# A change to a kernel

A Trainium2 kernel in raw Bass. Each change is traced through the code before it is run; then its result is given, and at the end why.

## The inputs

From the reference program:

~~~python
D_MODEL = 1024
BATCH = 1
SEQ = 512
DEPTH = 2
HEAD_DIM = 64
N_HEADS_A = D_MODEL // (2 * HEAD_DIM)
N_KV_GROUPS = 2
HEADS_PER_GROUP = N_HEADS_A // N_KV_GROUPS
A_WIDTH = N_HEADS_A * HEAD_DIM
KV_WIDTH = N_KV_GROUPS * HEAD_DIM
ROPE_DIM = HEAD_DIM // 4
ROPE_THETA = 500000.0
CMP_BLOCK = 32
CMP_STRIDE = 16
CMP_HIDDEN = 2 * HEAD_DIM
SEL_BLOCK = 64
SEL_TOPK = 16
WINDOW = 512
Q_CHUNK = 128
N_BRANCH = 3
CONV_WIDTH = 3
B_WIDTH = D_MODEL - A_WIDTH
P_IN = A_WIDTH + 6 * KV_WIDTH + N_BRANCH * N_HEADS_A + 3 * B_WIDTH
POOL_WINDOWS = (2, 4, 8, 16)
POOL_GROUP = D_MODEL // len(POOL_WINDOWS)
D_FF = 2816
N_EVEN = (DEPTH + 1) // 2
N_ODD = DEPTH // 2
EPS = 1e-6
NEG = -1e30
kernel_name = 'hybrid_nsa_shortconv_pool_macaron'
_drawn_inputs = setup_inputs
def setup_inputs(seed: int = 0) -> dict:
    key = jax.random.key(seed)
    ks = jax.random.split(key, 20)
    f32 = jnp.float32
    def nrm(k, shape, fan_in):
        return jax.random.normal(k, shape, f32) * (fan_in ** -0.5)
    def gain(k, shape):
        return 1.0 + 0.02 * jax.random.normal(k, shape, f32)
    x = jax.random.normal(ks[0], (BATCH, SEQ, D_MODEL), f32)
    positions = jnp.broadcast_to(jnp.arange(SEQ, dtype=jnp.int32), (BATCH, SEQ))
    return {
        'x': x,
        'positions': positions,
        'ffn_norm': gain(ks[1], (DEPTH, 2, D_MODEL)),
        'ffn_w_gate': nrm(ks[2], (DEPTH, 2, D_MODEL, D_FF), D_MODEL),
        'ffn_w_up': nrm(ks[3], (DEPTH, 2, D_MODEL, D_FF), D_MODEL),
        'ffn_w_down': nrm(ks[4], (DEPTH, 2, D_FF, D_MODEL), D_FF),
        'mix_norm': gain(ks[5], (DEPTH, D_MODEL)),
        'hyb_w_in': nrm(ks[6], (N_EVEN, D_MODEL, P_IN), D_MODEL),
        'hyb_q_norm': gain(ks[7], (N_EVEN, HEAD_DIM)),
        'hyb_k_norm': gain(ks[8], (N_EVEN, N_BRANCH, HEAD_DIM)),
        'hyb_cmp_pos': 0.02 * jax.random.normal(ks[9], (N_EVEN, 2, CMP_BLOCK, HEAD_DIM), f32),
        'hyb_cmp_w1': nrm(ks[10], (N_EVEN, 2, CMP_BLOCK * HEAD_DIM, CMP_HIDDEN), CMP_BLOCK * HEAD_DIM),
        'hyb_cmp_w2': nrm(ks[11], (N_EVEN, 2, CMP_HIDDEN, HEAD_DIM), CMP_HIDDEN),
        'hyb_conv_w': nrm(ks[12], (N_EVEN, CONV_WIDTH, B_WIDTH), CONV_WIDTH),
        'hyb_w_out': nrm(ks[13], (N_EVEN, A_WIDTH + B_WIDTH, D_MODEL), A_WIDTH + B_WIDTH),
        'pool_w': nrm(ks[14], (N_ODD, len(POOL_WINDOWS), POOL_GROUP, POOL_GROUP), POOL_GROUP),
        'pool_scale': 0.5 + 0.05 * jax.random.normal(ks[15], (N_ODD, D_MODEL), f32),
    }
def setup_inputs(seed=0):
    import zlib
    import numpy as np
    out = dict(_drawn_inputs(seed))
    spreads = {}
    factors = {'ffn_norm': 3.444,
     'hyb_q_norm': 8.0,
     'hyb_k_norm': 8.0,
     'hyb_cmp_pos': 8.0,
     'pool_scale': 8.0}
    for name, (base, spread) in spreads.items():
        noise = np.random.default_rng([zlib.crc32(name.encode()), seed]).standard_normal(out[name].shape)
        drawn = base * np.exp(spread * noise) if base else spread * noise
        out[name] = jnp.asarray(drawn.astype(out[name].dtype))
    for name, factor in factors.items():
        out[name] = (out[name] * factor).astype(out[name].dtype)
    return out
~~~

## The kernel

This version passes the check below. Parts that the changes do not touch are left out, as marked.

~~~python
from contextlib import ExitStack
import numpy as np
import concourse.bass as bass
from concourse import mybir
F32 = mybir.dt.float32
F32R = mybir.dt.float32r
BF16 = mybir.dt.bfloat16
I32 = mybir.dt.int32
ALU = mybir.AluOpType
ACT = mybir.ActivationFunctionType
AX_X = mybir.AxisListType.X
P = 128
T = 512
D = 1024
KD = D // P
F = 2816
KF = F // P
KH2 = KF // 2
DH = 64
HEADS = 8
NQ = 4
NC = 31
NCP = 32
EPS = 1e-6
NEG = -1e30
TE = T + 16
# ... lines 27 to 31 left out
U_FFN = {0: 0}
U_MIX = U_FFN[0] + 2 * KF + 2 * KD
U_W1 = U_MIX + 7
U_LOOP = U_W1 + 4
# ... lines 36 to 58 stand in the diff
def tile_order(version):
    return [*range(LATE, KD - 1), *range(LATE), KD - 1] if version == 2 else [*range(KD)]
STATS = ["x0", "x1", "ks", "kw", "q0", "q1", "q2", "kc", "q3", "x2", "x3", "x4", "x5"]
AUX = ["gains", "rows", "pos", "rot_ks", "rot_kw", "t_vs", "t_vw", "t_gates", "rot_q0", "rot_q1", "rot_q2", "w2", "rot_kc",
       "t_vc", "rot_q3"]
LAST_P = 24
OUT_AFTER = ((0, 1), (2, 3), (4, 5), (6, 7))
OUT_PARTS = ((0, 2), (2, 4), (4, 6), (6, 7), (7, 8))
R_FFN, R_MIX, R_PSC, R_CONV, R_QN, R_KN, R_POS, N_ROWS = 0, 32, 48, 56, 68, 69, 72, 104
C_ID, C_ONE, C_BLK, C_ROT, C_MASK = 0, 128, 256, 384, 512
# ... lines 69 to 78 stand in the diff
    c[:, C_BLK:C_BLK + P] = (r[:, None] // DH == r[None, :] // DH)
    for d in range(P):
# ... lines 81 to 86 left out
    c[:, C_MASK:C_MASK + P] = np.where(r[None, :] > r[:, None], NEG, 0.0)
    n = np.arange(NCP)
    for q in range(NQ):
# ... lines 90 to 99 stand in the diff
    for bits in (9, 20):
        part = np.floor(rest * 2.0 ** bits) / 2.0 ** bits
# ... lines 102 to 110 left out
def build(nc, A, out):
    with ExitStack() as ctx:
        def sb(name, shape, dt=F32, where=ctx):
            return where.enter_context(nc.sbuf_tensor(name, shape, dt))
        def sem(name):
            return ctx.enter_context(nc.semaphore(name))
        consts = sb("consts", [P, N_CONST])
        ident_b = sb("ident_b", [P, P], BF16)
        ones_r = sb("ones_r", [P, P], F32R)
        mask_b = sb("mask_b", [P, P + NQ * NCP], BF16)
        cols = sb("cols", [P, N_ROWS])
        x_t = sb("x_t", [P, KD * T])
        with ExitStack() as before_output:
            xg_hi = sb("xg_hi", [P, KD * T], F32R, before_output)
        out_rows = sb("out_rows", [P, NQ, D])
        xg_lo = sb("xg_lo", [P, KD * T], F32R)
        raw = sb("raw", [P, 4, KH2 * P])
        w_hi = sb("w_hi", [P, 2, KH2 * P], F32R)
        w_lo = sb("w_lo", [P, 2, KH2 * P], F32R)
# ... lines 130 to 133 left out
        work2, sq, ss, ms = (scratch[:, i, :] for i in range(4))
        rstd = sb("rstd", [P, T])
        cos_t = sb("cos_t", [P, TE])
        sin_t = sb("sin_t", [P, TE])
# ... lines 138 to 144 stand in the diff
            x_in = sb("x_in", [P, NQ, D], F32, once)
            rows = sb("rows", [N_ROWS, P], F32, once)
            pos_i = sb("pos_i", [1, T], I32, once)
            pos_f = sb("pos_f", [1, T], F32, once)
        with ExitStack() as ffn_ctx:
            act_hi = sb("act_hi", [P, KF * T], F32R, ffn_ctx)
            act_lo = sb("act_lo", [P, KF * T], F32R, ffn_ctx)
        with ExitStack() as mix_ctx:
# ... lines 153 to 177 left out
            gate = mb("gate", [P, 2, NQ * 24])
            small = mb("small", [P, 2, 10])
# ... lines 180 to 188 stand in the diff
        ps_aux = ctx.enter_context(nc.psum_tensor("ps_aux", [P, T], F32))
        raw_landed = [sem(f"raw_landed{i}") for i in range(4)]
# ... lines 191 to 200 left out
        lo_ready = sem("lo_ready")
        unit_done = sem("unit_done")
# ... lines 203 to 205 left out
        x_ready = sem("x_ready")
        xg_hi_ready = sem("xg_hi_ready")
        xg_lo_ready = sem("xg_lo_ready")
        sq_ready = sem("sq_ready")
        ss_step = sem("ss_step")
        ss_hi_ready = sem("ss_hi_ready")
        ss_lo_ready = sem("ss_lo_ready")
        stat_done = sem("stat_done")
        ms_ready = sem("ms_ready")
        root_ready = sem("root_ready")
# ... lines 216 to 220 left out
        act_lo_ready = sem("act_lo_ready")
# ... lines 222 to 226 left out
        pair_step = sem("pair_step")
# ... lines 228 to 234 stand in the diff
        turn_ready = sem("turn_ready")
# ... lines 236 to 279 left out
        pt_lo_ready = sem("pt_lo_ready")
# ... lines 281 to 289 stand in the diff
        ident = consts[:, C_ID:C_ID + P]
        ones = consts[:, C_ONE:C_ONE + P]
        block_ones = consts[:, C_BLK:C_BLK + P]
        rot = consts[:, C_ROT:C_ROT + P]
        freq = consts[:, C_FREQ:C_FREQ + 1]
        def tile_of(tensor, d):
            return tensor[:, bass.ds(d * T, T)]
# ... lines 297 to 299 left out
        def square_of(d):
            return scratch[:, 1 - d % 2, :]
        def head_tiles(name):
            return STATS.index(name) - STATS.index("ks") + 1
        def turned_parts(slot_):
            if slot_:
                return pt_b[:, 0, :], pt_b[:, 1, :]
            return xg_hi[:, 4 * T:8 * T], xg_lo[:, 4 * T:8 * T]
        def prob_of(s):
            if s % 4 < 2:
                return prob[:, s % 4, :]
# ... lines 311 to 332 stand in the diff
            def load_x(h):
                for q in range(NQ):
                    sp.dma_start(x_in[:, q, h * T:(h + 1) * T],
                                 A["x"][0, q * P:(q + 1) * P, h * T:(h + 1) * T]).then_inc(x_landed[NQ * h + q], 16)
            def load(n, i, *parts):
                at_least(sp, lo_ready, n - 3 + 4 * i)
                for dst, src in parts:
                    sp.dma_start(dst, src).then_inc(raw_landed[n % 4], 16)
            def slot(n, blocks=KD):
                return raw[:, n % 4, 0:blocks * P].rearrange("p (k f) -> p k f", f=P)
            def blocks_of(w):
                return w.rearrange("(k p) f -> p k f", p=P)
# ... lines 345 to 354 left out
            def load_vectors():
# ... lines 356 to 362 left out
                sp.dma_start(rows[R_POS:N_ROWS, :], A["hyb_cmp_pos"].rearrange("l c (j e) d -> (l c j) (e d)", e=2)).then_inc(rows_landed, 16)
                sp.dma_start(pos_i[:, :], A["positions"]).then_inc(pos_landed, 16)
                for g in range(2):
                    sp.dma_start(w2_raw[:, :, g, :], A["hyb_cmp_w2"][0].rearrange("c h d -> h c d")).then_inc(w2_landed, 16)
            def load_ffn(ffn):
# ... lines 368 to 373 left out
                else:
# ... lines 375 to 382 stand in the diff
                load(U_MIX + u, 0, (slot(U_MIX + u), blocks_of(w_in[:, col:col + P])))
            for u in range(4):
                w1 = A["hyb_cmp_w1"][0, u // 2][(u % 2) * KD * P:(u % 2 + 1) * KD * P, :]
# ... lines 386 to 395 left out
            for d in range(KD):
                n = U_OUT + d
                w = w_out[:, d * P:(d + 1) * P]
                load(n, 0, *((slot(n)[g * DH:(g + 1) * DH, 0:4, :],
# ... lines 400 to 409 stand in the diff
                sp.dma_start(out[0, :, first * P:end * P].rearrange("(q p) f -> p q f", p=P),
                             out_rows[:, :, first * P:end * P]).then_inc(out_stored, 16)
            sp.wait_ge(out_stored, 16 * len(OUT_PARTS))
        @block.tensor
        def _(pe):
            mm = nc.tensor.matmul
            def three(bank, hi, lo, x_hi, x_lo, first, last, **kw):
                mm(bank, hi, x_hi, start=first, stop=False, **kw)
                mm(bank, hi, x_lo, start=False, stop=False, **kw)
                return mm(bank, lo, x_hi, start=False, stop=last, **kw)
            def stat(index, weights, source, cols_=T):
# ... lines 421 to 427 stand in the diff
            def first_unit():
                for place, k in enumerate(FIRST_ORDER):
# ... lines 430 to 444 left out
            def unit(n, i, bank, x_hi, x_lo, k0=0, first=True, last=True, version=None, midway=None):
                pe.wait_ge(lo_ready, n + 1 + 4 * i)
                order = range(BLOCKS[n]) if version is None else tile_order(version)
                for place, k in enumerate(order):
                    if midway and place == midway[0]:
                        midway[1]()
                    if version is not None:
                        pe.wait_ge(xg_lo_ready, KD * XG_OF[version] + place + 1)
                    last_mm = three(bank, w_hi[:, n % 2, k * P:(k + 1) * P], w_lo[:, n % 2, k * P:(k + 1) * P],
                                    tile_of(x_hi, k0 + k), tile_of(x_lo, k0 + k),
                                    first and place == 0, last and place == BLOCKS[n] - 1)
                last_mm.then_inc(unit_done, 1)
            def up(ffn, version, i, peeled):
                for u in range(4):
# ... lines 459 to 461 left out
                    if peeled and version == 0:
                        if u == 0:
                            first_unit()
# ... lines 465 to 472 stand in the diff
                            turn_rows()
                        if u == 3:
                            pe.wait_ge(aux_free, AUX.index("pos"))
                            pe.wait_ge(pos_ready, 1)
                            mm(ps_aux[:, :], ones[0:1, :], pos_f[0:1, :], start=True, stop=True).then_inc(aux_done, 1)
            def spread_rstd():
                pe.wait_ge(const_landed, 16)
                pe.wait_ge(diag_ready, 1)
                for q in range(NQ):
                    last_mm = mm(ps_stat[:, q * P:(q + 1) * P], ones, work2[:, q * P:(q + 1) * P], start=True, stop=True)
                last_mm.then_inc(stat_done, 1)
# ... lines 484 to 487 left out
            def down(ffn, version_out, i, leaving=False):
                for u in range(4):
                    n, d, h = U_FFN[ffn] + 2 * KF + u, 2 * i + u // 2, u % 2
                    if h == 0:
                        pe.wait_ge(x_ready, KD * version_out + d - 1)
                    pe.wait_ge(act_lo_ready, KF * ffn + (h + 1) * KH2)
                    unit(n, i, ps_y[:, u // 2, :], act_hi, act_lo, k0=h * KH2, first=(h == 0), last=(h == 1))
                    if leaving:
                        for o in OUT_AFTER[u]:
                            leave(o)
            def leave(d):
                pe.wait_ge(x_ready, KD * 6 + d + 1)
# ... lines 500 to 504 left out
            def run_ffn(ffn, version, version_out):
# ... lines 506 to 512 stand in the diff
            pe.wait_ge(ident_landed, 16)
            pe.wait_ge(gains_landed, 16)
            nc.tensor.transpose(ps_aux[:, 0:R_MIX], rows[0:R_MIX, :], ident[0:R_MIX, 0:R_MIX]).then_inc(aux_done, 1)
            def turn_x(q, tiles):
                pe.wait_ge(x_landed[NQ * (tiles[0] // 4) + q], 16)
                for d in tiles:
                    if d == 5 and q == 0:
                        pe.wait_ge(aux_free, 1)
                    if d >= 6 and q == 0:
                        pe.wait_ge(x_ready, COPY_ORDER.index(d - 6) + 1)
# ... lines 523 to 708 left out
            def from_attention(d):
                n = U_OUT + d
                for k in range(4):
                    last_mm = three(ps_s[:, 2 + d % 2, :], w_hi[:, n % 2, k * P:(k + 1) * P],
                                    w_lo[:, n % 2, k * P:(k + 1) * P],
                                    tile_of(xg_hi, k), tile_of(xg_lo, k), False, k == 3)
                last_mm.then_inc(unit_done, 1)
# ... lines 716 to 721 left out
            for d in range(2, KD):
                from_conv(d)
# ... lines 724 to 747 stand in the diff
            def copy(dst, src):
                return nc.scalar.copy(dst, src)
            def split(n, i=0):
                at_least(act, unit_done, n - 1 + 4 * i)
                act.wait_ge(raw_landed[n % 4], landed_by(n) + 16 * DMAS[n] * i)
                copy(w_hi[:, n % 2, 0:BLOCKS[n] * P], raw[:, n % 4, 0:BLOCKS[n] * P]).then_inc(hi_ready, 1)
            def xg_high(d, gain):
                nc.scalar.activation(tile_of(xg_hi, d), tile_of(x_t, d), ACT.Copy,
                                     scale=cols[:, bass.ds(gain + d, 1)]).then_inc(xg_hi_ready, 1)
            def take_x(version, d, gain, odd=None):
                at_least(act, ss_step, KD * version + d - 1)
                act.wait_ge(x_ready, KD * version + d + 1)
                if gain is not None:
                    xg_high(d, gain)
                nc.scalar.activation(square_of(d % 2 if odd is None else odd), tile_of(x_t, d),
                                     ACT.Square).then_inc(sq_ready, 1)
            def sums_high(version):
                act.wait_ge(ss_step, KD * (version + 1))
                copy(ss_parts[:, 0, :], ss[:, :]).then_inc(ss_hi_ready, 1)
            def root(name, width, cols_=T, i=0):
                index = STATS.index(name) + i
                act.wait_ge(stat_done, index + 1)
                at_least(act, root_ready, index)
                nc.scalar.activation(ms[:, 0:cols_], ps_stat[:, 0:cols_], ACT.Sqrt, scale=1.0 / width,
                                     bias=eps_col[:, :]).then_inc(ms_ready, 1)
# ... lines 773 to 786 left out
            def down(ffn, version_out, gain, b, i, last=False):
                for u in range(4):
                    d = 2 * (b + i) + u // 2
                    n = U_FFN[ffn] + 2 * KF + 4 * b + u + 2
                    if n < U_END:
                        split(n, i)
                    if u % 2 and version_out < 6:
                        take_x(version_out, d, gain, u // 2)
            def square_tokens(h, q):
                act.wait_ge(x_landed[NQ * h + q], 16)
                at = NQ * h + q
                nc.scalar.activation(squared_tokens[at], x_in[:, q, h * T:(h + 1) * T], ACT.Square,
                                     accum_out=sums_t[:, at:at + 1]).then_inc(token_sq, 1)
            def first_high(d):
                if d == 0:
                    act.wait_ge(x_ready, 1)
                else:
                    act.wait_ge(x_turned, d + 1)
                nc.scalar.activation(tile_of(xg_hi, d), turned_banks[d] if d else tile_of(x_t, 0), ACT.Copy,
                                     scale=cols[:, R_FFN + d:R_FFN + d + 1]).then_inc(xg_hi_ready, 1)
            def first_root():
                for q in range(1, NQ):
                    square_tokens(1, q)
# ... lines 810 to 818 stand in the diff
                    first_root()
                nc.scalar.preload_act_table(ACT.Silu)
                up(ffn, 0, 0, first=True)
                with act.Fori(1, KF // 2 - 1) as i:
                    up(ffn, 0, i)
                up(ffn, KF // 2 - 1, 0)
                if ffn == 0:
# ... lines 826 to 832 stand in the diff
                copy(ident_b[:, :], ident).then_inc(consts_cast, 1)
                copy(mask_b[:, :], consts[:, C_MASK:C_CMASK + NQ * NCP]).then_inc(consts_cast, 1)
                act.wait_ge(turn_ready, 1)
                nc.scalar.activation(turns, ang, ACT.Abs).then_inc(trig_ready, 1)
                nc.scalar.activation(sin_t[:, 0:T], ang, ACT.Sin).then_inc(trig_ready, 1)
                act.wait_ge(trig_ready, 2)
                nc.scalar.activation(cos_t[:, 0:T], turns, ACT.Sin, scale=-1.0,
                                     bias=half[:, :]).then_inc(trig_ready, 1)
            act.dma_start(consts[:, 0:P], A["consts"][:, 0:P]).then_inc(ident_landed, 16)
            act.dma_start(rows[R_FFN:R_MIX, :], A["ffn_norm"].rearrange("l h (k p) -> (l h k) p", p=P)).then_inc(gains_landed, 16)
# ... lines 843 to 1023 left out
            act.wait_ge(unit_done, U_OUT + KD)
            for d in range(LATE):
                xg_high(d, R_FFN + 8)
# ... lines 1027 to 1068 stand in the diff
            tt = nc.vector.tensor_tensor
            stt = nc.vector.scalar_tensor_tensor
            ts = nc.vector.tensor_scalar
            steps = [0]
            def then(ins):
                steps[0] += 1
                ins.then_inc(dve_step, 1)
                dve.wait_ge(dve_step, steps[0])
            def split(n, i=0):
                dve.wait_ge(hi_ready, n + 1 + 4 * i)
                size = BLOCKS[n] * P
# ... lines 1080 to 1086 stand in the diff
                    at_least(dve, gained, head_tiles(name) - 1 + i)
                dve.wait_ge(ms_ready, STATS.index(name) + i + 1)
                nc.vector.reciprocal(dst, ms[:, 0:cols_]).then_inc(root_ready, 1)
            def xg_low(version, d, gain):
                place = tile_order(2).index(d) if version == 2 else d
                dve.wait_ge(xg_hi_ready, KD * XG_OF[version] + place + 1)
                stt(tile_of(xg_lo, d), tile_of(x_t, d), cols[:, bass.ds(gain + d, 1)], f32(tile_of(xg_hi, d)),
                    ALU.mult, ALU.subtract).then_inc(xg_lo_ready, 1)
# ... lines 1095 to 1123 left out
            def down(ffn, version_out, gain, b, i):
                for u in range(4):
                    n, d = U_FFN[ffn] + 2 * KF + 4 * b + u, 2 * (b + i) + u // 2
                    if n + 2 < U_END:
                        split(n + 2, i)
                    if u % 2:
                        dve.wait_ge(unit_done, n + 1 + 4 * i)
                        stt(tile_of(x_t, d), ps_y[:, u // 2, :], 0.5, tile_of(x_t, d), ALU.mult,
                            ALU.add).then_inc(x_ready, 1)
                        if gain is not None:
                            xg_low(version_out, d, gain)
                    if version_out == 6 and b:
                        for o in OUT_AFTER[u]:
                            leave(o)
# ... lines 1138 to 1144 left out
            def first_rstd():
# ... lines 1146 to 1148 left out
                tt(root_t, sums_t[:, 0:NQ], sums_t[:, NQ:2 * NQ], ALU.add).then_inc(ss_step, KD)
                dve.wait_ge(pos_landed, 16)
                nc.vector.tensor_copy(pos_f[:, :], pos_i[:, :]).then_inc(pos_ready, 1)
                dve.wait_ge(ms_ready, 1)
                nc.vector.reciprocal(rstd_t, root_t).then_inc(token_rstd, 1)
                dve.wait_ge(token_rstd, 1)
                for q in range(NQ):
                    last = ts(work2[:, q * P:(q + 1) * P], ident, rstd_t[:, q:q + 1], None, ALU.mult)
                last.then_inc(diag_ready, 1)
            def positions():
# ... lines 1159 to 1167 stand in the diff
                    first_rstd()
                up(ffn, version, 0, 0, first=True)
                if version == 0:
                    dve.wait_ge(const_landed, 16)
                    dve.wait_ge(aux_done, AUX.index("pos") + 1)
                    ts(ang, ps_aux[:, :], freq, None, ALU.mult).then_inc(aux_free, 1)
                with dve.Fori(1, KF // 2 - 1) as i:
                    up(ffn, version, 0, i)
# ... lines 1176 to 1183 stand in the diff
            copy_x(0)
            first_low(1)
# ... lines 1186 to 1193 left out
            def scaled(n, p, dst, src_rows=slice(0, P), i=0):
                dve.wait_ge(unit_done, n + 1 + 4 * i)
                bank = ps_y[:, 0, :] if p == LAST_P else ps_s[:, p % 4, :]
# ... lines 1197 to 1450 left out
            for d in range(KD):
                split(U_OUT + d + 2)
                dve.wait_ge(unit_done, U_OUT + d + 1)
                tt(tile_of(x_t, d), ps_s[:, 2 + d % 2, :], tile_of(x_t, d), ALU.add).then_inc(x_ready, 1)
                if LATE <= d < KD - 1:
                    xg_low(2, d, R_FFN + 8)
            for d in (*range(LATE), KD - 1):
# ... lines 1458 to 1506 stand in the diff
            tt = nc.gpsimd.tensor_tensor
            ts = nc.gpsimd.tensor_scalar
            steps = [0]
            def then(ins):
                steps[0] += 1
                ins.then_inc(pool_step, 1)
                pool.wait_ge(pool_step, steps[0])
            def sums(version, tiles=KD):
                for d in range(tiles):
                    pool.wait_ge(sq_ready, KD * (version - 1) + d + 1)
                    if d == 0:
                        at_least(pool, stat_done, STATS.index(f"x{version}"))
# ... lines 1519 to 1525 stand in the diff
                tt(m1[:, :], work[:, slot_, :], cos_t[:, 0:T], ALU.mult).then_inc(m1_ready, 1)
            nc.gpsimd.memset(sin_t[:, T:TE], 0.0)
            then(nc.gpsimd.memset(cos_t[:, T:TE], 0.0))
# ... lines 1529 to 1535 left out
            ts(ang, ang, 3.1415925, -3.1415925, ALU.min, ALU.max).then_inc(turn_ready, 1)
# ... lines 1537 to 1569 left out
            pool.wait_ge(unit_done, U_OUT)
            for slot_ in range(2):
                for part in turned_parts(slot_):
                    zeros = part.rearrange("p (b k h q) -> p b k h q", b=2, k=4, h=2)[:, :, 2 * slot_ + 1, 0, :]
                    last = tt(zeros, consts[:, 0:2 * P].rearrange("p (b q) -> p b q", b=2),
                              consts[:, 0:2 * P].rearrange("p (b q) -> p b q", b=2), ALU.subtract)
            last.then_inc(probs_zeroed, 1)
            with pool.Fori(0, 8) as head:
# ... lines 1578 to 1597 stand in the diff
    import concourse.bacc as bacc
# ... lines 1599 to 1608 left out
~~~

## The check

Each version is built for the chip and then run in the instruction-level simulator with its race detector on. The run must end, and the outputs must be finite and agree with the reference within bounds. A version can fail by a data race, a semaphore race, a deadlock, NaN or inf, wrong values, a read of memory that it has not written, or a refusal by the build. The simulator fills memory that was never written with NaN and refuses most reads of bytes that still belong to an earlier tile. The race detector takes semaphore waits and drains, with what follows from them, as order. Queue order serves between TensorE's matmuls and transposes, except in the row-tile case below; on another engine it does not order a compute instruction's write after an earlier compute instruction's read, whatever the distance. It also counts as data races, when nothing orders them, two engines on one PSUM bank and 32-partition quadrant, reads included; two matmuls from different row tiles of one tiling mode into one bank and quadrant; and two Pool instructions in which different Q7 cores both read or both write the same 16 partitions, the cores being counted from each operand's start partition. A wait on an engine's compute instruction covers its earlier compute instructions. Most reads of SBUF or PSUM bytes last written under another tensor's name are refused, padding included.

## Change 1, to the kernel above

~~~diff
--- before.py
+++ after.py
@@ -36,23 +36,28 @@
 U_OUT = U_LOOP + 16
 U_FFN[1] = U_OUT + KD
 U_FFN[2] = U_FFN[1] + 2 * KF + 2 * KD
-U_POOL = U_FFN[2] + 2 * KF + 2 * KD
-U_FFN[3] = U_POOL + 4
+U_TAIL = U_FFN[2] + 2 * KF + 2 * KD - 4
+U_GROUP = (U_TAIL + 2, U_TAIL + 4, U_TAIL + 6, U_TAIL + 7)
+U_FFN[3] = U_TAIL + 8
 U_END = U_FFN[3] + 2 * KF + 2 * KD
 BLOCKS = [KD] * U_END
 DMAS = [1] * U_END
 for ffn in range(4):
     for u in range(2 * KD):
         BLOCKS[U_FFN[ffn] + 2 * KF + u] = KH2
+for n in range(U_TAIL, U_FFN[3]):
+    BLOCKS[n] = 4 if n in U_GROUP else KH2
 for u in range(4):
-    BLOCKS[U_POOL + u] = 4
     DMAS[U_LOOP + 4 * u] = 2
 for u in range(KD):
     DMAS[U_OUT + u] = 3
 def landed_by(n):
     return 16 * sum(DMAS[m] for m in range(n % 4, n + 1, 4))
 XG_OF = {version: version for version in range(6)}
-POOL_ORDER = (0, 3, 1, 2)
+WINDOWS = (2, 4, 8, 16)
+BAND_AT = (0, 129, 260, 395)
+N_BAND = 538
+SUMS_OF = {1: 1, 2: 2, 3: 3, 5: 4}
 LATE = NQ
 COPY_ORDER = (0, 1, 4, 3, 2, 5, 6, 7)
 FIRST_ORDER = (1, 0, 2, 3, 4, 5, 6, 7)
@@ -69,10 +74,10 @@
 C_CMASK = 640
 C_FREQ = 768
 C_VALID = 769
-C_POOL = 770
-N_CONST = C_POOL + 64
+N_CONST = 770
+C_BAND = P
 def shape_constants():
-    c = np.zeros((P, N_CONST), np.float32)
+    c = np.zeros((P, N_CONST + 2 * N_BAND), np.float32)
     r = np.arange(P)
     c[:, C_ID:C_ID + P] = np.eye(P)
     c[:, C_ONE:C_ONE + P] = 1.0
@@ -90,10 +95,12 @@
         bad = (16 * n[None, :] + 31 > q * P + r[:, None]) | (n[None, :] >= NC)
         c[:, C_CMASK + q * NCP:C_CMASK + (q + 1) * NCP] = np.where(bad, NEG, 0.0)
     c[:, C_VALID] = r >= 31
-    c[:, C_POOL] = 0.0
-    c[:, C_POOL + 1:C_POOL + 16] = 1.0
-    for g, w in ((1, 4), (2, 8), (3, 16)):
-        c[:, C_POOL + 16 * g:C_POOL + 16 * g + 16] = w / np.minimum(np.arange(16) + 1, w)
+    for g, w in enumerate(WINDOWS):
+        later = np.arange(P - 1 + w)[None, :] - r[:, None]
+        inside = (later >= 0) & (later < w)
+        counts = np.minimum(np.arange(P - 1 + w) + 1, w)[None, :]
+        for at, many in ((0, w), (N_BAND, counts)):
+            c[:, N_CONST + at + BAND_AT[g]:N_CONST + at + BAND_AT[g] + P - 1 + w] = inside / many - (later == 0)
     return c
 def circle_parts():
     out, rest = [], 2 * np.pi
@@ -138,7 +145,7 @@
         w2_raw = sb("w2_raw", [P, 2, 2, DH])
         half = sb("half", [P, 1])
         token = sb("token", [P, 80])
-        sums_t, root_t, rstd_t = token[:, 0:8], token[:, 8:12], token[:, 12:16]
+        sums_t, root_t, rstd_t, one_col = token[:, 0:8], token[:, 8:12], token[:, 12:16], token[:, 16:17]
         ang, turns, step_ = sin_t[:, 0:T], cos_t[:, 0:T], ss[:, :]
         eps_col = sb("eps_col", [P, 1])
         with ExitStack() as once:
@@ -180,9 +187,8 @@
             small_c = mb("small_c", [P, 5, NQ])
             w2_hi, w2_lo = (q_parts[:, i, 0:2 * P].rearrange("p (c d) -> p c d", c=2) for i in range(2))
         with ExitStack() as pool_ctx:
-            h_pad = sb("h_pad", [P, KD, TE], F32, pool_ctx)
-            sums_v = [sb(f"sums_v{i}", [P, 2, TE], F32, pool_ctx) for i in range(2)]
-            sums_p = [sb(f"sums_p{i}", [P, 2, TE], F32, pool_ctx) for i in range(2)]
+            z_t = sb("z_t", [P, NQ, D], F32, pool_ctx)
+            sq_tiles = sb("sq_tiles", [P, KD, T], F32, pool_ctx)
         ps_s = ctx.enter_context(nc.psum_tensor("ps_s", [P, 4, T], F32))
         ps_y = ctx.enter_context(nc.psum_tensor("ps_y", [P, 2, T], F32))
         ps_stat = ctx.enter_context(nc.psum_tensor("ps_stat", [P, T], F32))
@@ -228,7 +234,6 @@
         odd_ready = sem("odd_ready")
         max_step = sem("max_step")
         sum_step = sem("sum_step")
-        pool_zeroed = sem("pool_zeroed")
         kc_hi_ready = sem("kc_hi_ready")
         conv_step = sem("conv_step")
         kc_ready = sem("kc_ready")
@@ -281,9 +286,12 @@
         pv_done = sem("pv_done")
         o_hi_ready = sem("o_hi_ready")
         o_lo_ready = sem("o_lo_ready")
-        y_copied = sem("y_copied")
-        z_ready = sem("z_ready")
-        less_z = sem("less_z")
+        band_landed = sem("band_landed")
+        band_zeroed = sem("band_zeroed")
+        z_done = sem("z_done")
+        z_by_act = sem("z_by_act")
+        z_by_dve = sem("z_by_dve")
+        band_done = sem("band_done")
         out_turned = sem("out_turned")
         out_copied = sem("out_copied")
         out_stored = sem("out_stored")
@@ -311,22 +319,17 @@
             return scratch[:, 2 * (s % 4) - 4:2 * (s % 4) - 2, :].rearrange("p b k -> p (b k)")
         def f32(ap):
             return ap.bitcast(F32)
-        def normed(tt, g):
-            z = h_pad[:, 2 * g:2 * g + 2, 16:TE]
-            return tt(z, z, rstd[:, :].unsqueeze(1).to_broadcast([P, 2, T]), ALU.mult)
-        def window_sum(tt, then, g, buffers):
-            src = h_pad[:, 2 * g:2 * g + 2, :]
-            for level in range(g + 1):
-                dst, back = buffers[level % 2], 1 << level
-                then(tt(dst[:, :, 16:TE], src[:, :, 16 - back:TE - back], src[:, :, 16:TE],
-                        ALU.add if g else ALU.subtract))
-                src = dst
-            then(tt(src[:, :, 16:32], src[:, :, 16:32],
-                    consts[:, C_POOL + 16 * g:C_POOL + 16 * g + 16].unsqueeze(1).to_broadcast([P, 2, 16]), ALU.mult))
-            return src
-        def x_less_z(tt, g):
-            x = x_t[:, 2 * g * T:(2 * g + 2) * T].rearrange("p (k t) -> p k t", k=2)
-            return tt(x, x, h_pad[:, 2 * g:2 * g + 2, 16:TE], ALU.subtract)
+        late_banks = [ps_stat[:, :], ps_y[:, 0, :], ps_y[:, 1, :], ps_aux[:, :]]
+        z_banks = [[ps_s[:, b, :] for b in range(NQ)], late_banks]
+        band_banks = [ps_s[:, 1, :], ps_s[:, 2, :], ps_s[:, 3, :], ps_aux[:, :], ps_stat[:, :], ps_y[:, 0, :], ps_y[:, 1, :],
+                      ps_s[:, 1, :]]
+        def band(g, b):
+            width = min(T, b * P + P - 1 + WINDOWS[g]) - b * P
+            if b:
+                return consts[:, C_BAND + BAND_AT[g]:C_BAND + BAND_AT[g] + width]
+            if g < 3:
+                return cos_t[:, BAND_AT[g]:BAND_AT[g] + width]
+            return sin_t[:, 0:width]
         block = ctx.enter_context(nc.Block())
         @block.sync
         def _(sp):
@@ -375,8 +378,25 @@
                     load_up(ffn, 0)
                 with sp.Fori(1, KF // 2) as i:
                     load_up(ffn, i)
-                with sp.Fori(0, KD // 2) as i:
+                with sp.Fori(0, KD // 2 - (ffn == 2)) as i:
                     load_down(ffn, i)
+            def load_bands():
+                sp.wait_ge(unit_done, U_OUT + KD)
+                sp.wait_ge(x_ready, 3 * KD)
+                early = N_CONST + N_BAND
+                sp.dma_start(consts[:, C_BAND:C_BAND + N_BAND], A["consts"][:, N_CONST:early]).then_inc(band_landed, 16)
+                sp.dma_start(cos_t[:, 0:BAND_AT[3]], A["consts"][:, early:early + BAND_AT[3]]).then_inc(band_landed, 16)
+                sp.dma_start(sin_t[:, 0:N_BAND - BAND_AT[3]],
+                             A["consts"][:, early + BAND_AT[3]:early + N_BAND]).then_inc(band_landed, 16)
+            def load_tail():
+                w = A["ffn_w_down"][1, 0]
+                for n in range(U_TAIL, U_FFN[3]):
+                    if n in U_GROUP:
+                        load(n, 0, (raw[:, n % 4, 0:4 * P].rearrange("p (k f) -> p k f", k=2),
+                                    blocks_of(A["pool_w"][0, U_GROUP.index(n)])))
+                    else:
+                        d, h = (KD - 2, n - U_TAIL) if n < U_TAIL + 2 else (KD - 1, (n - U_TAIL - 3) // 2)
+                        load(n, 0, (slot(n, KH2), blocks_of(w[h * KH2 * P:(h + 1) * KH2 * P, d * P:(d + 1) * P])))
             load_ffn(0)
             w_in = A["hyb_w_in"][0]
             for u, col in enumerate((COL_KS, COL_KW, COL_KC, COL_VC, COL_VS, COL_VW, COL_G)):
@@ -400,10 +420,9 @@
                               w[g * 4 * DH:(g + 1) * 4 * DH, :].rearrange("(j p) f -> p j f", p=DH)) for g in range(2)),
                      (slot(n)[:, 4:8, :], blocks_of(w[T:2 * T, :])))
             load_ffn(1)
+            load_bands()
             load_ffn(2)
-            for u, g in enumerate(POOL_ORDER):
-                n = U_POOL + u
-                load(n, 0, (raw[:, n % 4, 0:4 * P].rearrange("p (k f) -> p k f", k=2), blocks_of(A["pool_w"][0, g])))
+            load_tail()
             load_ffn(3)
             for first, end in OUT_PARTS:
                 sp.wait_ge(out_copied, end)
@@ -421,7 +440,7 @@
                 at_least(pe, ms_ready, index)
                 mm(ps_stat[:, 0:cols_], weights, source, start=True, stop=True).then_inc(stat_done, 1)
             def total_stat(version):
-                pe.wait_ge(ss_lo_ready, version)
+                pe.wait_ge(ss_lo_ready, SUMS_OF[version])
                 at_least(pe, ms_ready, STATS.index(f"x{version}"))
                 mm(ps_stat[:, :], ones_r[:, :], ss_parts[:, 0, :], start=True, stop=False)
                 mm(ps_stat[:, :], ones_r[:, :], ss_parts[:, 1, :], start=False, stop=True).then_inc(stat_done, 1)
@@ -465,8 +484,9 @@
                             continue
                         if u >= 2:
                             pe.wait_ge(x_ready, COPY_ORDER.index(4 if u == 2 else 3) + 1)
+                    stat_unit, stat_place = (2, 2) if version == 5 else (1, 4)
                     unit(n, i, ps_s[:, (u % 2) * 2 + u // 2, :], xg_hi, xg_lo, version=version if fresh else None,
-                         midway=(4, lambda: total_stat(version)) if peeled and u == 1 and version else None)
+                         midway=(stat_place, lambda: total_stat(version)) if peeled and u == stat_unit and version else None)
                     if peeled and version == 0:
                         if u == 2:
                             spread_rstd()
@@ -506,7 +526,7 @@
                 up(ffn, version, 0, True)
                 with pe.Fori(1, KF // 2) as i:
                     up(ffn, version, i, False)
-                with pe.Fori(0, KD // 2 - (ffn == 3)) as i:
+                with pe.Fori(0, KD // 2 - (ffn >= 2)) as i:
                     down(ffn, version_out, i)
                 if ffn == 3:
                     down(ffn, version_out, KD // 2 - 1, leaving=True)
@@ -724,24 +744,78 @@
                 from_attention(d)
             run_ffn(1, 2, 3)
             run_ffn(2, 3, 4)
-            banks = [ps_s[:, 0, :], ps_s[:, 1, :], ps_s[:, 2, :], ps_s[:, 3, :], ps_y[:, 0, :], ps_y[:, 1, :],
-                     ps_aux[:, :], ps_stat[:, :]]
-            for u, g in enumerate(POOL_ORDER):
-                n = U_POOL + u
-                pe.wait_ge(lo_ready, n + 1)
+            def last_down(n, d, h):
+                if h == 0:
+                    pe.wait_ge(x_ready, KD * 4 + d - 1)
+                pe.wait_ge(act_lo_ready, KF * 2 + (h + 1) * KH2)
+                unit(n, 0, ps_y[:, d % 2, :], act_hi, act_lo, k0=h * KH2, first=h == 0, last=h == 1)
+            def mix(g, b, k):
+                n, bank = U_GROUP[g], z_banks[g // 2][b][:, g % 2 * 2 * P:(g % 2 + 1) * 2 * P]
+                token_hi, token_lo = (x[:, (2 * g + k) * T + b * P:(2 * g + k) * T + (b + 1) * P] for x in (xg_hi, xg_lo))
+                w_h, w_l = (w[:, n % 2, k * 2 * P:(k + 1) * 2 * P] for w in (w_hi, w_lo))
+                mm(bank, token_hi, w_h, start=k == 0, stop=False)
+                mm(bank, token_hi, w_l, start=False, stop=False)
+                return mm(bank, token_lo, w_h, start=False, stop=k == 1)
+            def mix_group(g):
+                pe.wait_ge(lo_ready, U_GROUP[g] + 1)
                 pe.wait_ge(xg_lo_ready, KD * XG_OF[4] + 2 * g + 2)
-                if u == 2:
-                    pe.wait_ge(x_ready, KD * 5)
-                if u == 3:
-                    pe.wait_ge(ms_ready, STATS.index("x4") + 1)
-                for o in range(2):
+                for b in range(NQ):
                     for k in range(2):
-                        at = (2 * k + o) * P
-                        last_mm = three(banks[2 * u + o], w_hi[:, n % 2, at:at + P], w_lo[:, n % 2, at:at + P],
-                                        tile_of(xg_hi, 2 * g + k), tile_of(xg_lo, 2 * g + k), k == 0, k == 1)
+                        last_mm = mix(g, b, k)
                 last_mm.then_inc(unit_done, 1)
-                if u == 1:
-                    total_stat(4)
+            def token_sums():
+                pe.wait_ge(ss_step, KD * 5)
+                pe.wait_ge(sq_ready, KD * 4)
+                for b in range(NQ):
+                    mm(ps_aux[:, b:b + 1], ss[:, b * P:(b + 1) * P], one_col, start=True, stop=False)
+                    last_mm = mm(ps_aux[:, b:b + 1], square_of(KD - 1)[:, b * P:(b + 1) * P], one_col, start=False, stop=True)
+                last_mm.then_inc(stat_done, 1)
+            def band_product(d):
+                g, bank = d // 2, band_banks[d]
+                if d == 0:
+                    pe.wait_ge(z_by_act, 2)
+                    pe.wait_ge(z_by_dve, 2)
+                if d == 3:
+                    pe.wait_ge(z_by_act, 4)
+                    pe.wait_ge(z_by_dve, 4)
+                if d == KD - 1:
+                    pe.wait_ge(x_ready, KD * 5 + 1)
+                mm(bank, mask_b[:, 0:P], mask_b[:, 0:P].unsqueeze(1).to_broadcast([P, NQ, P]), start=True, stop=False)
+                for b in range(NQ):
+                    cols_ = band(g, b)
+                    last_mm = mm(bank[:, b * P:b * P + cols_.shape[1]], z_t[:, b, d * P:(d + 1) * P], cols_, start=False,
+                                 stop=b == NQ - 1)
+                last_mm.then_inc(band_done, 1)
+            last_down(U_TAIL, KD - 2, 0)
+            last_down(U_TAIL + 1, KD - 2, 1)
+            mix_group(0)
+            last_down(U_TAIL + 3, KD - 1, 0)
+            mix_group(1)
+            last_down(U_TAIL + 5, KD - 1, 1)
+            pe.wait_ge(lo_ready, U_GROUP[2] + 1)
+            pe.wait_ge(xg_lo_ready, KD * XG_OF[4] + 6)
+            pe.wait_ge(x_ready, KD * 4 + KD - 1)
+            for b in range(NQ - 1):
+                if b == 2:
+                    pe.wait_ge(x_ready, KD * 4 + KD)
+                for k in range(2):
+                    mix(2, b, k)
+            token_sums()
+            pe.wait_ge(lo_ready, U_GROUP[3] + 1)
+            pe.wait_ge(xg_lo_ready, KD * XG_OF[4] + 7)
+            for b in range(NQ - 1):
+                mix(3, b, 0)
+            pe.wait_ge(ms_ready, STATS.index("x4") + 1)
+            mix(2, NQ - 1, 0)
+            mix(2, NQ - 1, 1).then_inc(unit_done, 1)
+            mix(3, NQ - 1, 0)
+            pe.wait_ge(xg_lo_ready, KD * XG_OF[4] + 8)
+            for b in range(NQ):
+                mix(3, b, 1).then_inc(z_done if b < NQ - 1 else unit_done, 1)
+            pe.wait_ge(band_landed, 16 * 3)
+            pe.wait_ge(band_zeroed, 1)
+            for d in range(KD):
+                band_product(d)
             run_ffn(3, 5, 6)
         @block.scalar
         def _(act):
@@ -810,9 +884,12 @@
                 act.wait_ge(ss_step, KD)
                 nc.scalar.activation(root_t, root_t, ACT.Sqrt, scale=1.0 / D, bias=eps_col[:, :]).then_inc(ms_ready, 1)
             def run_ffn(ffn, version, version_out, gain):
+                if version == 5:
+                    split(U_FFN[ffn] + 2)
                 if version:
                     sums_high(version)
-                split(U_FFN[ffn] + 2)
+                if version != 5:
+                    split(U_FFN[ffn] + 2)
                 if version:
                     root(f"x{version}", D)
                 else:
@@ -826,7 +903,8 @@
                     rope_tables()
                 with act.Fori(0, KD // 2 - 1) as i:
                     down(ffn, version_out, gain, 0, i)
-                down(ffn, version_out, gain, KD // 2 - 1, 0)
+                if ffn != 2:
+                    down(ffn, version_out, gain, KD // 2 - 1, 0)
             def rope_tables():
                 act.wait_ge(const_landed, 16)
                 copy(ones_r[:, :], ones)
@@ -1027,42 +1105,37 @@
             take_x(2, KD - 1, R_FFN + 8)
             run_ffn(1, 2, 3, R_FFN + 16)
             run_ffn(2, 3, 4, R_MIX + KD)
-            banks = [ps_s[:, 0, :], ps_s[:, 1, :], ps_s[:, 2, :], ps_s[:, 3, :], ps_y[:, 0, :], ps_y[:, 1, :],
-                     ps_aux[:, :], ps_stat[:, :]]
-            def take_product(u):
-                act.wait_ge(unit_done, U_POOL + u + 1)
-                for o in range(2):
-                    d = 2 * POOL_ORDER[u] + o
-                    last = nc.scalar.activation(h_pad[:, d, 16:TE], banks[2 * u + o], ACT.Copy,
-                                                scale=cols[:, R_PSC + d:R_PSC + d + 1])
-                last.then_inc(y_copied, 1)
-            def gained_x(g):
-                for d in (2 * g, 2 * g + 1):
-                    act.wait_ge(x_ready, KD * 5 + d + 1)
-                    xg_high(d, R_FFN + 24)
-            def square_x(d):
-                act.wait_ge(ss_step, KD * 5 + d - 1)
-                nc.scalar.activation(square_of(d), tile_of(x_t, d), ACT.Square).then_inc(sq_ready, 1)
+            def scale_tokens(half, b):
+                nc.scalar.activation(z_t[:, b, half * T:(half + 1) * T], z_banks[half][b], ACT.Copy,
+                                     scale=rstd_t[:, b:b + 1]).then_inc(z_by_act, 1)
+            def pooled(d):
+                act.wait_ge(x_ready, KD * 5 + d + 1)
+                xg_high(d, R_FFN + 24)
+                nc.scalar.activation(sq_tiles[:, d, :], tile_of(x_t, d), ACT.Square).then_inc(sq_ready, 1)
+            split(U_TAIL + 2)
+            split(U_TAIL + 3)
+            take_x(4, KD - 2, R_MIX + KD)
+            split(U_TAIL + 4)
+            split(U_TAIL + 5)
             nc.scalar.preload_act_table(ACT.Sqrt)
-            split(U_POOL + 2)
-            sums_high(4)
-            take_product(0)
-            root("x4", D)
-            take_product(1)
-            split(U_POOL + 3)
-            take_product(2)
-            split(U_POOL + 4)
-            take_product(3)
-            split(U_POOL + 5)
-            gained_x(0)
-            gained_x(1)
-            square_x(0)
-            square_x(1)
-            gained_x(2)
-            square_x(2)
-            gained_x(3)
-            for d in range(3, KD):
-                square_x(d)
+            split(U_TAIL + 6)
+            split(U_TAIL + 7)
+            act.wait_ge(ss_step, KD * 4 + KD - 2)
+            act.wait_ge(x_ready, KD * 4 + KD)
+            nc.scalar.activation(square_of(KD - 1), tile_of(x_t, KD - 1), ACT.Square).then_inc(sq_ready, 1)
+            xg_high(KD - 1, R_MIX + KD)
+            act.wait_ge(stat_done, STATS.index("x4") + 1)
+            nc.scalar.activation(root_t, ps_aux[:, 0:NQ], ACT.Sqrt, scale=1.0 / D, bias=eps_col[:, :]).then_inc(ms_ready, 1)
+            act.wait_ge(root_ready, STATS.index("x4") + 1)
+            for b in (0, 2):
+                scale_tokens(0, b)
+            split(U_TAIL + 8)
+            for b in (0, 2):
+                act.wait_ge(z_done, b + 1)
+                scale_tokens(1, b)
+            split(U_TAIL + 9)
+            for d in range(KD):
+                pooled(d)
             run_ffn(3, 5, 6, None)
         @block.vector
         def _(dve):
@@ -1080,7 +1153,7 @@
                 tt(w_lo[:, n % 2, 0:size], raw[:, n % 4, 0:size], f32(w_hi[:, n % 2, 0:size]),
                    ALU.subtract).then_inc(lo_ready, 1)
             def sums_low(version):
-                dve.wait_ge(ss_hi_ready, version)
+                dve.wait_ge(ss_hi_ready, SUMS_OF[version])
                 tt(ss_parts[:, 1, :], ss[:, :], f32(ss_parts[:, 0, :]), ALU.subtract).then_inc(ss_lo_ready, 1)
             def invert(name, dst, cols_=T, i=0):
                 if name[0] != "x":
@@ -1159,9 +1232,12 @@
                 dve.wait_ge(aux_done, AUX.index("rows") + 1)
                 nc.vector.tensor_copy(cols[:, R_MIX:N_ROWS], ps_aux[:, R_MIX:N_ROWS]).then_inc(aux_free, 1)
             def run_ffn(ffn, version, version_out, gain):
+                if version == 5:
+                    split(U_FFN[ffn] + 2)
                 if version:
                     sums_low(version)
-                split(U_FFN[ffn] + 2)
+                if version != 5:
+                    split(U_FFN[ffn] + 2)
                 if version:
                     invert(f"x{version}", rstd[:, :])
                 else:
@@ -1176,8 +1252,10 @@
                 up(ffn, version, KF // 2 - 1, 0)
                 with dve.Fori(0, KD // 2 - 1) as i:
                     down(ffn, version_out, gain, 0, i)
-                down(ffn, version_out, gain, KD // 2 - 1, 0)
+                if ffn != 2:
+                    down(ffn, version_out, gain, KD // 2 - 1, 0)
             nc.vector.memset(eps_col[:, :], EPS)
+            nc.vector.memset(one_col, 1.0)
             then(nc.vector.memset(half[:, :], float(np.pi / 2)))
             dve.wait_ge(aux_done, 1)
             nc.vector.tensor_copy(cols[:, 0:R_MIX], ps_aux[:, 0:R_MIX]).then_inc(aux_free, 1)
@@ -1458,49 +1536,41 @@
                 xg_low(2, d, R_FFN + 8)
             run_ffn(1, 2, 3, R_FFN + 16)
             run_ffn(2, 3, 4, R_MIX + KD)
-            def pool_group(g, meanwhile=None):
-                dve.wait_ge(y_copied, POOL_ORDER.index(g) + 1)
-                z = normed(tt, g)
-                if g == 2:
-                    z.then_inc(z_ready, 1)
-                    dve.wait_ge(z_ready, 1)
-                else:
-                    then(z)
-                if meanwhile is not None:
-                    split(meanwhile)
-                total = window_sum(tt, then, g, sums_v)
-                if g == 2:
-                    dve.wait_ge(less_z, 2)
-                elif g == 1:
-                    then(x_less_z(tt, g))
-                add_mean(g, total)
-            def add_mean(g, total):
-                for o in range(2):
-                    x = tile_of(x_t, 2 * g + o)
-                    stt(x, total[:, o, 16:TE], 1.0 / (2 << g), x, ALU.mult, ALU.add).then_inc(x_ready, 1)
-            def lows(g):
-                for d in (2 * g, 2 * g + 1):
-                    xg_low(5, d, R_FFN + 24)
-            split(U_POOL + 2)
-            sums_low(4)
-            invert("x4", rstd[:, :])
+            def add_down(n, d):
+                dve.wait_ge(unit_done, n + 1)
+                stt(tile_of(x_t, d), ps_y[:, d % 2, :], 0.5, tile_of(x_t, d), ALU.mult, ALU.add).then_inc(x_ready, 1)
+            def scale_tokens(half, b):
+                ts(z_t[:, b, half * T:(half + 1) * T], z_banks[half][b], rstd_t[:, b:b + 1], None,
+                   ALU.mult).then_inc(z_by_dve, 1)
+            def add_pooled(d):
+                dve.wait_ge(band_done, d + 1)
+                stt(tile_of(x_t, d), band_banks[d], cols[:, R_PSC + d:R_PSC + d + 1], tile_of(x_t, d), ALU.mult,
+                    ALU.add).then_inc(x_ready, 1)
+            split(U_TAIL + 2)
+            add_down(U_TAIL + 1, KD - 2)
+            split(U_TAIL + 3)
+            xg_low(4, KD - 2, R_MIX + KD)
+            split(U_TAIL + 4)
+            split(U_TAIL + 5)
+            split(U_TAIL + 6)
+            add_down(U_TAIL + 5, KD - 1)
+            split(U_TAIL + 7)
+            xg_low(4, KD - 1, R_MIX + KD)
+            dve.wait_ge(ms_ready, STATS.index("x4") + 1)
+            nc.vector.reciprocal(rstd_t, root_t).then_inc(root_ready, 1)
             dve.wait_ge(root_ready, STATS.index("x4") + 1)
-            dve.wait_ge(pool_zeroed, 1)
-            pool_group(0, meanwhile=U_POOL + 3)
-            split(U_POOL + 4)
-            pool_group(1)
-            lows(0)
-            split(U_POOL + 5)
-            pool_group(2)
-            lows(1)
-            dve.wait_ge(less_z, 1)
-            add_mean(3, sums_p[1])
-            lows(2)
-            lows(3)
-            for d in range(KD // 2, KD):
-                dve.wait_ge(sq_ready, KD * 4 + d + 1)
-                dve.wait_ge(ss_step, KD * 5 + d)
-                tt(ss[:, :], ss[:, :], square_of(d), ALU.add).then_inc(ss_step, 1)
+            for b in (1, 3):
+                scale_tokens(0, b)
+            dve.wait_ge(z_done, 2)
+            scale_tokens(1, 1)
+            dve.wait_ge(unit_done, U_TAIL + 8)
+            scale_tokens(1, 3)
+            split(U_TAIL + 8)
+            for d in range(KD):
+                add_pooled(d)
+                xg_low(5, d, R_FFN + 24)
+                if d == 3:
+                    split(U_TAIL + 9)
             run_ffn(3, 5, 6, None)
         @block.gpsimd
         def _(pool):
@@ -1519,7 +1589,7 @@
                         nc.gpsimd.tensor_copy(ss[:, :], square_of(d)).then_inc(ss_step, 1)
                     else:
                         pool.wait_ge(ss_step, KD * version + d)
-                        tt(ss[:, :], ss[:, :], square_of(d), ALU.add).then_inc(ss_step, 1)
+                        tt(ss[:, :], ss[:, :], square_of(d), ALU.add).then_inc(ss_step, KD - d if d == tiles - 1 else 1)
             def cosine(name, slot_, i=0):
                 pool.wait_ge(gained, head_tiles(name) + i)
                 at_least(pool, rope_ready, head_tiles(name) - 1 + i)
@@ -1578,20 +1648,17 @@
                 pool.wait_ge(c_scale_ready, head + 1)
                 tt(prob_c[:, :, :], prob_c[:, :, :], small_c[:, 3, :].unsqueeze(2).to_broadcast([P, NQ, NCP]),
                    ALU.mult).then_inc(c_p_scaled, 1)
-            for version in (2, 3, 4):
-                sums(version)
-            for pad in (h_pad, *sums_v, *sums_p):
-                last = nc.gpsimd.memset(pad[:, :, 0:16], 0.0)
-            last.then_inc(pool_zeroed, 1)
-            pool.wait_ge(pool_zeroed, 1)
-            pool.wait_ge(root_ready, STATS.index("x4") + 1)
-            pool.wait_ge(y_copied, POOL_ORDER.index(3) + 1)
-            then(normed(tt, 3))
-            window_sum(tt, then, 3, sums_p)
-            x_less_z(tt, 3).then_inc(less_z, 1)
-            pool.wait_ge(z_ready, 1)
-            x_less_z(tt, 2).then_inc(less_z, 1)
-            sums(5, KD // 2)
+            sums(2)
+            nc.gpsimd.memset(mask_b[:, :], 0.0).then_inc(band_zeroed, 1)
+            sums(3)
+            sums(4, KD - 1)
+            pool.wait_ge(xg_lo_ready, KD * XG_OF[5] + 4)
+            pool.wait_ge(sq_ready, KD * 4 + 2)
+            tt(ss[:, :], sq_tiles[:, 0, :], sq_tiles[:, 1, :], ALU.add).then_inc(ss_step, 2)
+            for d in range(2, KD):
+                pool.wait_ge(sq_ready, KD * 4 + d + 1)
+                pool.wait_ge(ss_step, KD * 5 + d)
+                tt(ss[:, :], ss[:, :], sq_tiles[:, d, :], ALU.add).then_inc(ss_step, 1)
 _INS = ["x", "positions", "ffn_norm", "ffn_w_gate", "ffn_w_up", "ffn_w_down", "mix_norm", "hyb_w_in", "hyb_q_norm",
         "hyb_k_norm", "hyb_cmp_pos", "hyb_cmp_w1", "hyb_cmp_w2", "hyb_conv_w", "hyb_w_out", "pool_w", "pool_scale"]
 def kernel(**inputs):
~~~

### Trace

1. The hunks, in diff order.
- Unit numbering: `U_TAIL`, `U_GROUP`, `U_FFN[3]`, `BLOCKS`, plus `BAND_AT`, `SUMS_OF`.
- Constants: `N_CONST` becomes 770, and 2×538 band columns are added to the DRAM array.
- `one_col = token[:, 16:17]`.
- `pool_ctx` now holds `z_t` and `sq_tiles`.
- Six semaphores are added and four removed.
- New bank lists and `band(g, b)`.
- SP: `load_bands`, `load_tail`, and one fewer down trip for ffn 2.
- PE: `SUMS_OF`, the place of `total_stat(5)`, and the tail, token sums and band products.
- ACT and DVE: the order in `run_ffn(3)`, the tail, `scale_tokens`, `pooled`, `add_pooled`.
- Pool: `sums(4, KD - 1)`, the memset of `mask_b`, and sums over `sq_tiles`.

2. Numbering. Let B = `U_FFN[2]`. Then `U_TAIL` = B+44+16-4 = B+56, and `U_FFN[3]` = B+64, the same number as before. Down loops of three trips cover B+44..B+55. ACT's `split(n, i)` runs two ahead, so it covers B+46..B+57, and the tail's first split is `U_TAIL + 2`. Units +0, +1, +3, +5 have 11 blocks and +2, +4, +6, +7 have 4. The later loop over `BLOCKS` overrides the earlier one. `load_tail` gives d=6, h=0,1 and then (n-U_TAIL-3)//2 = 0,1 for d=7. These agree with the PE calls.

3. Does `unit_done` stay one per unit? Units 0 and 1, group 0, unit 3, group 1 and unit 5 each give one. `mix(2, NQ - 1, 1)` gives +6. `mix(3, b, 1)` gives `z_done` for b=0..2 and `unit_done` for b=3. Eight in all, in numeric order.

4. Down tail banks. `last_down(U_TAIL, 6, 0)` writes ps_y 0 after `x_ready` 37, when d=4 has been read. Unit +3 writes ps_y 1 after 38, when d=5 has been read. `mix(2,1)` overwrites ps_y 0 after `x_ready` 39 (`add_down` of 6), and `mix(2,2)` overwrites ps_y 1 after 40. The wait at b == 2 closes that PSUM hazard.

5. Accumulation bits. `start` clears a whole bank's bits, so could one group cut another? Group 0 finishes each bank's columns 0:256 before group 1 starts on 256:512. In ps_stat and the ps_y banks, group 2 is complete before `mix(3, b, 0)` starts, and no start follows there before `mix(3, b, 1)`. In ps_aux the order is token sums, then `ms_ready` 12, then group 2 whole, then group 3. The PSUM page of the Trainium skill says cleared bits keep their data, so finished columns survive.

6. Token sums. Pool's `sums(4, 7)` adds tiles 0..6. Its increments are six of 1 and then KD-6 = 2, reaching 40. ACT squares tile 7 into scratch 0 after `ss_step` 38, which is the add of tile 5, that slot's last reader. PE waits for `ss_step` 40 and `sq_ready` 32. With `ss` as lhsT and a [P,1] column, the sum falls on token partitions, as the per-partition scale needs. `one_col` is memset at DVE's start, before the `dve_step` wait. No printed line writes it again; other uses of `token` in omitted lines cannot be seen.

7. Circular wait around x4? PE's sums need ACT's square, which needs `x_ready` 40. DVE's `add_down(U_TAIL + 5)` needs `split(U_TAIL + 6)`, whose ACT half waits for `unit_done` U_TAIL+5, reached by group 1. ACT's `split(U_TAIL + 7)` needs U_TAIL+6, given by the last down unit. ACT writes `xg_high(7)` before waiting on `stat_done` 12, and DVE writes both last xg_lo tiles before `ms_ready` 12. PE passes on to group 3. There is no cycle.

8. z. ACT reads ps_s 0, 2 and DVE 1, 3, always different banks, after `root_ready` 12, which follows the token sums and so group 1. For half 1, ACT waits for `z_done` 1 and 3, DVE for `z_done` 2 and then `unit_done` U_TAIL+8. PE is then in other banks. ACT's `split(U_TAIL + 8)` waits for U_TAIL+7, given by group 2, which frees that weight slot.

9. Band values and places. Widths 129, 131, 135, 143 give starts 0, 129, 260, 395 and total 538. `cos_t` takes 395 of 528 columns and `sin_t` 143. Block 0 uses counts min(c+1, w), later blocks w; both subtract one at `later == 0`, giving mean minus z. For b=3 the width is min(512, ...)-384 = 128, so nothing runs past the bank. Pool scale is per feature and commutes with this token sum.

10. Are the overwritten constants still needed? `load_bands` writes consts 128:666 after `unit_done` U_OUT+8 and `x_ready` 24. The identity in 0:128 stays for the output. `ones_r` is a separate copy. The rotation tables fed attention, whose PE consumers precede that `unit_done`. PE waits for all 48 of `band_landed`. The initial consts load is in omitted lines, so its source slice cannot be checked.

11. The zero product. `mask_b` is cleared after `sums(2)`, which waits for `sq_ready` 16; ACT's last such square follows `unit_done` U_OUT+KD, so attention has read the mask. `band_zeroed` orders PE. The zero product sets the bits of all 512 columns, so overlapping bands accumulate. Its moving operand is [P, 4, 128] against a [P, 512] bank: 512 columns either way. Would the builder demand equal ranks? The Trainium skill does not say; the element count fits one bank.

12. Band banks. d=0,1,2 use ps_s 1..3 after both half-0 counts are 2. d=3..6 use ps_aux, ps_stat and ps_y after both are 4. d=7 reuses ps_s 1 after `x_ready` 41, DVE's read of d=0. Half 0 holds features of d=0..3 and half 1 the rest. The FFN's ps_s 0 was read before `z_by_act` 2. ps_s 2, for its unit 1, follows unit 0's waits up to `xg_lo_ready` 48, behind every `add_pooled`.

13. Updating x. `add_pooled(d)` raises `x_ready` to 41+d, ACT then writes xg_hi and the square, and DVE's `xg_low` waits for that xg_hi, ordering its own read of x. The old x_t readers on ACT precede xg_hi count 40, which DVE waited for. Mix reads of xg_hi precede `band_done`.

14. Sums for version 5. Pool waits for `xg_lo_ready` 44; that passes band products 0..3, later on PE than the token sums' read of `ss`. Increments are 2 plus six, from 40 to 48, and `sums_high(5)` waits for 48. `SUMS_OF[5]` = 4 matches 1, 2, 3, 5. ACT and DVE split U_FFN[3]+2 before the sums, so PE unit 2 can reach `total_stat(5)` at place 2 without needing the root.

15. Storage. `z_t` and `sq_tiles` take 16 KiB each over the dead activations, whose last PE reader, unit +5, precedes the token sums. Each part of both is written before it is read. The new activations follow Pool's last read through `ss_step` 48, and the band products through `unit_done`.

16. Weighing. No race, cycle or wrong index appears. The riskiest access is the reuse of the down and statistics banks for z; `pe.wait_ge(x_ready, KD * 4 + KD - 1)`, `pe.wait_ge(x_ready, KD * 4 + KD)` and `pe.wait_ge(ms_ready, ...)` close it. Residual doubt lies in the broadcast operand's shape and omitted uses of the constants. The forecast is a pass.

Verdict before the run: it passes the check (chance of passing: 80 in 100).

### Result

The version passed the check. It also gave the right result on a Trainium2 chip.

## Why change 1 passed

A near version deadlocked:

~~~text
DeadlockException: Deadlock detected!
simulate(): machine quiescent with 52 timeline(s) still parked — deadlock:
  core 0 I-3789: parked on SemWait { wait: SyncWait { sync_type: semaphore, id: 128, ant_name: Some("xg_lo_ready"), wait_mode: sem_ge_imm, wait_value: Some(41), wait_reg: None }, receive_overhead_ns: 29 }
  core 0 I-3811: parked on Dev
~~~

From that version to this one:

~~~diff
--- before.py
+++ after.py
@@ -812,7 +812,5 @@
             pe.wait_ge(xg_lo_ready, KD * XG_OF[4] + 8)
             for b in range(NQ):
-                last_mm = mix(3, b, 1)
-                last_mm.then_inc(z_done, 1)
-            pe.wait_ge(z_done, NQ)
+                mix(3, b, 1).then_inc(z_done if b < NQ - 1 else unit_done, 1)
             pe.wait_ge(band_landed, 16 * 3)
             pe.wait_ge(band_zeroed, 1)
@@ -1564,7 +1562,8 @@
             for b in (1, 3):
                 scale_tokens(0, b)
-            for b in (1, 3):
-                dve.wait_ge(z_done, b + 1)
-                scale_tokens(1, b)
+            dve.wait_ge(z_done, 2)
+            scale_tokens(1, 1)
+            dve.wait_ge(unit_done, U_TAIL + 8)
+            scale_tokens(1, 3)
             split(U_TAIL + 8)
             for d in range(KD):
~~~

The easiest place to break is the last pooling unit's count. ACT issues `split(U_TAIL + 9)` before the `pooled(d)` loop, and `split` waits `unit_done` for n-1, here U_TAIL+8. Only the final product of group 3, unit `U_TAIL + 7`, can supply that value: `mix(3, b, 1).then_inc(z_done if b < NQ - 1 else unit_done, 1)`. DVE matches it with `dve.wait_ge(unit_done, U_TAIL + 8)` before `scale_tokens(1, 3)`.

The near version gave all four increments to `z_done`, so `unit_done` stopped at U_TAIL+7. `split(U_TAIL + 8)` needs only U_TAIL+7 and passed; `split(U_TAIL + 9)` parked ACT. `xg_high(0, ...)` for version 5 never ran, so DVE's `xg_low(5, 0, ...)` waited on xg_hi_ready 41. PE finished the band products, since `add_pooled(0)` alone gives `x_ready` 41. It then entered `run_ffn(3, 5, 6)`, whose first place waits for `xg_lo_ready` KD*5+1 = 41. That is the value in the message; I-3789 is likely this PE wait. The next `unit_done` could come only from PE after that wait, which closes the cycle.

The deciding rule comes from the code: every numbered unit must raise `unit_done` once, because later splits wait on absolute counts. The version shown also gave the right result on a chip.

The trace in hindsight. The forecast was right. Step 3 decided it: eight `unit_done` increments in the tail, with "b=3" of group 3 giving the last, is exactly what the near version lacked. Step 8 paired that count with DVE's wait. Step 7 followed the cycle only around x4, and no step followed `split(U_TAIL + 9)` to `xg_lo_ready` 41. The result settles step 11's doubt about the [P, 4, 128] moving operand, which the build accepted, and the left-out uses of `token` in step 6 and the initial consts load in step 10, both of which rested on unprinted lines.

To carry over. When new units join a numbered chain whose waits use absolute counts, count one increment of the chain's semaphore per unit, even where a unit's products signal another semaphore. Then follow the first later split that needs the last of those counts.
